# A change to a kernel

A Trainium2 kernel in raw Bass. Each change is traced through the code before it is run; then its result is given, and at the end why.

## The inputs

From the reference program:

~~~python
D_MODEL = 1024
BATCH = 1
SEQ = 256
DEPTH = 2
CHUNK = 64
N_MIXERS = 3
ROPE_THETA = 500000.0
EPS = 1e-6
NEG = -1e30
SWA_HEADS = 16
SWA_KV_HEADS = 2
SWA_HEAD_DIM = 64
SWA_WINDOW = 128
SWA_WINDOW_CHUNKS = SWA_WINDOW // CHUNK
SWA_ROT_DIM = SWA_HEAD_DIM // 4
SWA_QKV_DIM = (SWA_HEADS + 2 * SWA_KV_HEADS) * SWA_HEAD_DIM
SSM_D_INNER = 2 * D_MODEL
SSM_HEAD_DIM = 64
SSM_HEADS = SSM_D_INNER // SSM_HEAD_DIM
SSM_GROUPS = 8
SSM_STATE = 128
SSM_CONV = 4
SSM_BLOCK = CHUNK
SSM_CONV_DIM = SSM_D_INNER + 2 * SSM_GROUPS * SSM_STATE
SSM_IN_DIM = SSM_D_INNER + SSM_CONV_DIM + SSM_HEADS
MLA_HEADS = 16
MLA_Q_RANK = 768
MLA_KV_RANK = 256
MLA_NOPE_DIM = 64
MLA_ROPE_DIM = 32
MLA_V_DIM = 64
MLA_Q_BLOCK = 128
MLA_DOWN_DIM = MLA_Q_RANK + MLA_KV_RANK + MLA_ROPE_DIM
D_FF = 3584
N_EXPERTS = 8
TOP_K = 2
kernel_name = 'hybrid_swa_ssd_mla_moe_trunk'
~~~

The reference program's inputs, by name, type and shape:

~~~text
x: float32 [1, 256, 1024]
positions: int32 [1, 256]
ln_mix: float32 [2, 1024]
ln_ffn: float32 [2, 1024]
ln_final: float32 [1024]
swa_w_qkv: float32 [1, 1024, 1280]
swa_b_qkv: float32 [1, 1280]
swa_sinks: float32 [1, 16]
swa_w_o: float32 [1, 1024, 1024]
ssm_w_in: float32 [1, 1024, 6176]
ssm_conv_w: float32 [1, 4, 4096]
ssm_conv_b: float32 [1, 4096]
ssm_dt_bias: float32 [1, 32]
ssm_a_log: float32 [1, 32]
ssm_d: float32 [1, 32]
ssm_norm: float32 [1, 2048]
ssm_w_out: float32 [1, 2048, 1024]
mla_w_down: float32 [0, 1024, 1056]
mla_q_norm: float32 [0, 768]
mla_kv_norm: float32 [0, 256]
mla_w_uq: float32 [0, 768, 1536]
mla_w_ukv: float32 [0, 256, 2048]
mla_w_o: float32 [0, 1024, 1024]
ffn_w_gu: float32 [1, 1024, 7168]
ffn_w_down: float32 [1, 3584, 1024]
moe_w_router: float32 [1, 1024, 8]
moe_w_gu: float32 [1, 8, 1024, 7168]
moe_w_down: float32 [1, 8, 3584, 1024]
~~~

## The kernel

This version passes the check below. Parts that the changes do not touch are left out, as marked.

~~~python
import math
from contextlib import ExitStack
import numpy as np
import concourse.bass as bass
from concourse import mybir
ALU = mybir.AluOpType
ACT = mybir.ActivationFunctionType
F32 = mybir.dt.float32
F32R = mybir.dt.float32r
I32 = mybir.dt.int32
BF16 = mybir.dt.bfloat16
AXX = mybir.AxisListType.X
AXXY = mybir.AxisListType.XY
P = 128
T = 256
TT = T // P
D = 1024
KD = D // P
# ... lines 19 to 31 left out
KI = DI // P
G, REP, N = 8, 4, 128
# ... lines 34 to 36 left out
E = 8
RING = 6
# ... lines 39 to 52 stand in the diff
    ctx = ExitStack()
    def sb(name, shape, dt=F32):
        align = ALIGN if math.prod(shape[1:]) >= ALIGN // 4 else 32
        return ctx.enter_context(nc.sbuf_tensor(name, shape, dt, align_bytes=align))
    def sem(name):
        return ctx.enter_context(nc.semaphore(name))
    with ctx:
# ... lines 60 to 86 left out
        GR0, SO0, MOE0 = Z0 + 8, Z0 + 8 + 2 * G, Z0 + 8 + 2 * G + KI // 2
# ... lines 88 to 96 left out
        decay_mov, decay_stat, after, ident_r = phase(
            decay_mov=((TT, REP, P), F32R), decay_stat=((2, 3, P), F32R), after=((P,), F32R), ident_r=((P,), F32R))
# ... lines 99 to 102 left out
        chunk_used = sem("chunk_used")
        e_loaded = [sem(f"e_loaded{r}") for r in range(ERING)]
        def loads_until(n):
            return sum(16 * len(stream[m]) for m in range(n % RING, n + 1, RING))
        def chunk(n, w):
            return tuple(v[:, n % SPLIT, 0:SLOT // w * w].rearrange("p (k n) -> p k n", n=w) for v in (w_hi, w_lo))
        h = sb("h", [P, TT, D])
        xs = sb("xs", [P, TT, D])
        ident = sb("ident", [P, P])
# ... lines 112 to 118 stand in the diff
        cwT = sb("cwT", [P, CONV, CT])
        sinks_in = sb("sinks_in", [P, HEADS])
        sinks = sb("sinks", [P, HEADS])
# ... lines 122 to 129 left out
        column = trig[:].rearrange("p a t f -> p (a t f)")
        sm = sb("sm", [P, TT, 4, HEADS])
        dts = sb("dts", [P, 12, 2 * SH])
        rt = sb("rt", [P, 16, TT * E])
        acol = dts[:, 10:12].rearrange("p a b -> p (a b)")
        root_table = sb("root_table", [P, 8])
        zeros = sb("zeros", [P, 512])
        choice = sb("choice", [P, 2, TT, E])
        by_choice = sb("by_choice", [P, 2, TT, E])
# ... lines 139 to 147 stand in the diff
            oT_hi=((PAIRS, T), F32R), bias_q1=((512,), F32), mask_pair=((2 * CH,), BF16))
        oT_lo, = phase(oT_lo=((PAIRS, T), F32R))
# ... lines 150 to 160 left out
        z, _, acc, Xdt, arg, yg_T, sq_acc, XC_last, U = phase(
# ... lines 162 to 168 left out
        m_sg, m_hh, m_hT_a, m_hT_b, xgT, sel_first, logits_T, _, xg, yg, gain_row, cmp8 = phase(
            m_sg=((3, 512), F32), m_hh=((3, 512), F32), m_hT_a=((4, 3, P), F32), m_hT_b=((3, 3, P), F32),
            xgT=((KD, CAP), F32), sel_first=((TT, P), F32), logits_T=((T,), F32), under_xg=((4224,), F32),
            xg=((D,), F32), yg=((D,), F32), gain_row=((D,), F32), cmp8=((2, TT, E * E), F32))
# ... lines 173 to 177 left out
        bank = [ctx.enter_context(nc.psum_tensor(f"bank{i}", [P, 512], F32)) for i in range(8)]
        GATE, UP, DOWN = (0, 1, 2), (3, 4, 5), (6, 7, 5)
        FIRST_AT = [(6, 0), (5, 0), (5, 1), (4, 0), (4, 1), (4, 2), (3, 0), (3, 1)]
# ... lines 181 to 195 stand in the diff
            return (m_hT_a, k // 4, k % 4) if k < 16 else (m_hT_b, (k - 16) // 3, (k - 16) % 3)
        def place_of(head):
            return (head % 2) * PAIRS + head // 2
        x0_loaded, x1_loaded, ident_ready, gains0_loaded, gains0_T = map(
            sem, ("x0_loaded", "x1_loaded", "ident_ready", "gains0_loaded", "gains0_T"))
        gains0_sb, inv_ready = sem("gains0_sb"), sem("inv_ready")
# ... lines 202 to 214 left out
        c_dt, c_nabs, c_e, c_u1, c_ln, c_ea, c_dtA, c_acol, c_z, c_zs = map(
            sem, ("c_dt", "c_nabs", "c_e", "c_u1", "c_ln", "c_ea", "c_dtA", "c_acol", "c_z", "c_zs"))
        c_dt_parts, c_dt_sb = sem("c_dt_parts"), sem("c_dt_sb")
        c_sums, c_sumsT, c_parts, c_stat, c_abx, c_exp0 = map(
            sem, ("c_sums", "c_sumsT", "c_parts", "c_stat", "c_abx", "c_exp0"))
        c_proj, c_u, c_pad, c_conv, c_xc, c_xT, c_cb, c_abc, c_xd, c_exp, c_m, c_y, c_yadd = map(
            sem, ("c_proj", "c_u", "c_pad", "c_conv", "c_xc", "c_xT", "c_cb", "c_abc", "c_xd",
# ... lines 222 to 239 stand in the diff
        block = ctx.enter_context(nc.Block())
        @block.sync
        def _(sp):
            sp.dma_start(gains0[0:16, :], ln_mix.rearrange("l (k p) -> (l k) p", p=P)).then_inc(gains0_loaded, 16)
# ... lines 244 to 264 left out
            def expert_loads(at, e, a, b):
                for c in range(a, b):
                    sp.wait_ge(chunk_used, at * LAYER_CHUNKS + (MOE0 + c - ERING + 1))
                    expert_load(e, c)
            for c in range(RING):
                sp.wait_ge(lo_ready, MOE0 + c - RING + 1)
                expert_load(0, c)
# ... lines 272 to 283 stand in the diff
            sp.wait_ge(out_stored, 16 * TT)
        @block.gpsimd
        def _(pool_e):
            pool_e.memset(ident[:], 0.0)
            pool_e.drain()
            pool_e.affine_select(out=ident[:], in_=ident[:], compare_op=ALU.not_equal, fill=1.0, base=0,
                                 pattern=[[-1, P]], channel_multiplier=1).then_inc(ident_ready, 1)
            pool_e.memset(zeros[:], 0.0).then_inc(zeros_ready, 1)
# ... lines 292 to 295 left out
            pool_e.memset(ones[:], 1.0)
# ... lines 297 to 304 stand in the diff
            pool_e.affine_select(out=tri_lt[:], in_=tri_lt[:], compare_op=ALU.is_ge, fill=0.0, base=-1,
                                 pattern=[[1, P]], channel_multiplier=-1)
            pool_e.affine_select(out=jlt[:], in_=jlt[:], compare_op=ALU.is_ge, fill=0.0, base=-1,
# ... lines 308 to 311 left out
            for dst, a in ((bias_kv, 1024), (bias_q0, 0), (bias_q1, 512)):
                pool_e.dma_start(dst, swa_b_qkv[0, a:a + dst.shape[-1]].partition_broadcast(P)).then_inc(bias_loaded, 16)
            for dst, src in ((sinks_in, swa_sinks), (dtb, ssm_dt_bias), (alog, ssm_a_log), (dsk, ssm_d)):
                pool_e.dma_start(dst[:], src[0].partition_broadcast(P)).then_inc(bc_loaded, 16)
            pool_e.dma_start(rw[:], moe_w_router[0].rearrange("(k p) e -> p k e", p=P)).then_inc(bc_loaded, 16)
# ... lines 317 to 322 stand in the diff
            for i in range(ROUNDS * E * CAP // P):
# ... lines 324 to 334 stand in the diff
                pool_e.wait_ge(c_yTsb, 2 * g + 2)
# ... lines 336 to 339 left out
            pool_e.wait_ge(rows_ready, TT)
            pool_e.wait_ge(r_slots, 1)
            for t in range(TT):
                for i in range(2):
# ... lines 344 to 362 stand in the diff
                act.dma_start(h[:, t], x[0, t * P:(t + 1) * P]).then_inc(loaded, 16)
            for a, src in ((0, ln_ffn), (16, ssm_norm), (32, ssm_conv_b)):
                rows = src.rearrange("l (k p) -> (l k) p", p=P)
                act.dma_start(vecs[a:a + rows.shape[0], :], rows).then_inc(vec_loaded, 16)
# ... lines 367 to 597 left out
            act.wait_ge(r_max, 1)
            act.activation(rt[:, 2], rt[:, 1], ACT.Exp).then_inc(r_exp, 1)
            for k in range(KD):
                act.wait_ge(first_mm, FIRST_DONE[k])
# ... lines 602 to 667 stand in the diff
            act.activation(st[:, 4, 4:6], st[:, 4, 2:4], ACT.Sqrt).then_inc(sqrt_done, 1)
        @block.tensor
        def _(pe):
# ... lines 671 to 894 left out
            for k in range(KD):
                q = 32 * (k % 4)
                ins = pe.matmul(bank[6][q:q + SH, 0:T], dtw[:, k, :], hT[:, k, :], start=(k < 4), stop=(k >= 4),
                                tile_position=(0, q))
# ... lines 899 to 1057 left out
            pe.matmul(counts, ones[:], chosen[:, 1, :], start=False, stop=True).then_inc(r_cnt, 1)
            turn(2, 6)
            pe.wait_ge(sel_ready, 1)
            for k in range(KD):
                for t in range(TT):
                    ins = pe.matmul(first_rows[k], h[:, t, k * P:(k + 1) * P], sel_first[:, t, 0:CAP],
# ... lines 1064 to 1098 stand in the diff
                    ins.then_inc(chunk_used, 1)
# ... lines 1100 to 1163 stand in the diff
                dve.tensor_scalar(src[:, 2:4], src[:, 0:2], 1.0 / n, EPS, ALU.mult, ALU.add).then_inc(var, 1)
# ... lines 1165 to 1243 left out
            inv = inverse(st[:, 0], sqrt_done, 1)
# ... lines 1245 to 1357 left out
            def residual(t, n, ready):
                dve.wait_ge(*ready)
                hh = h[:, t, 512 * n:512 * (n + 1)]
# ... lines 1361 to 1485 left out
            def decay_parts():
# ... lines 1487 to 1498 left out
# ... lines 1499 to 1505 stand in the diff
                dve.tensor_tensor(decay_mov, arg[:, 2, 0:TT].unsqueeze(2).to_broadcast([P, TT, REP, P]),
                                  of_head.unsqueeze(1).unsqueeze(3).to_broadcast([P, TT, REP, P]),
# ... lines 1508 to 1575 left out
            for t in range(TT):
                dve.wait_ge(*((so_first, 1), (chunk_used, SO0 + KI // 2))[t])
                for n in range(2):
                    hh = h[:, t, 512 * n:512 * (n + 1)]
                    dve.scalar_tensor_tensor(hh, bank[2 * t + n][:], i[:, t:t + 1], hh, ALU.mult,
                                             ALU.add).then_inc(h_done, 1)
            r2 = [rt[:, i] for i in range(16)]
            r3 = [rt[:, i].rearrange("p (t e) -> p t e", t=TT) for i in range(16)]
# ... lines 1584 to 1601 left out
            inv = inverse(st[:, 3], sqrt_done, 4)
            dve.wait_ge(column_ready, 1)
            dve.wait_ge(r_cnt, 1)
            dve.scalar_tensor_tensor(rt[:, 11, 0:TT], r3[5][:, :, 0], -FAR, place[:, :, 0], ALU.mult, ALU.add)
            dve.drain()
            for t in range(TT):
# ... lines 1608 to 1633 stand in the diff
            dve.drain()
            dve.tensor_copy(slots_i[:], slots[:]).then_inc(r_slots, 1)
            dve.wait_ge(ffn_gain_loaded, 16)
# ... lines 1637 to 1706 stand in the diff
            i = root(4, D, st[:, 4], var_done, sqrt_done, 1, 5)
            dve.wait_ge(gain_loaded, 16)
# ... lines 1709 to 1727 left out
~~~

## The check

Each version is built for the chip and then run in the instruction-level simulator with its race detector on. The run must end, and the outputs must be finite and agree with the reference within bounds. A version can fail by a data race, a semaphore race, a deadlock, NaN or inf, wrong values, a read of memory that it has not written, or a refusal by the build. The simulator fills memory that was never written with NaN and refuses most reads of bytes that still belong to an earlier tile.

## Change 1, to the kernel above

~~~diff
--- before.py
+++ after.py
@@ -39,14 +39,19 @@
 SPLIT = 3
 FAR = 4096.0
 SLOT = 2048
+QUAD = 32
 CAP = 96
+SMALL = 64
 ROUNDS = -(-T // CAP)
-QUAD = 32
+RANK_AT = (0, 5, 1, 2, 6, 3, 4, 7)
+LARGE = 5
+GROUPS = tuple(CAP // QUAD if r < LARGE else SMALL // QUAD for r in RANK_AT)
+ROUND_ROWS = E * CAP
 BLOCKS = 4
 SETS = ((0, 512), (4 * 512, 384))
 ERING = 12
 LAYER_CHUNKS = 48
-CLEARED = ROUNDS * E * CAP // P + (ROUNDS - 1) * E + 1
+CLEARED = 2 * (ROUNDS * E * CAP // P + 1)
 def build(nc, x, positions, ln_mix, ln_ffn, ln_final, swa_w_qkv, swa_b_qkv, swa_sinks, swa_w_o,
           ssm_w_in, ssm_conv_w, ssm_conv_b, ssm_dt_bias, ssm_a_log, ssm_d, ssm_norm, ssm_w_out,
           ffn_w_gu, ffn_w_down, moe_w_router, moe_w_gu, moe_w_down, out):
@@ -112,7 +117,6 @@
         tri = sb("tri", [P, P])
         tri_lt = sb("tri_lt", [P, P])
         ones = sb("ones", [P, P])
-        first_slot = sb("first_slot", [P, TT, E])
         jlt = sb("jlt", [P, E, E])
         invf = sb("invf", [P, NF])
         vT = sb("vT", [P, P])
@@ -139,9 +143,15 @@
         gates = sb("gates", [P, 2, TT])
         slots = sb("slots", [P, 2, TT])
         slots_i = sb("slots_i", [P, 2, TT], I32)
-        last_i = sb("last_i", [P, 1], I32)
-        xg_rows = nc.dram_tensor("xg_rows", (ROUNDS * E, CAP, D), F32).ap()
-        y_rows = nc.dram_tensor("y_rows", (ROUNDS * E, CAP, D), F32).ap()
+        rounds_i = sb("rounds_i", [P, 1], I32)
+        order_i = sb("order_i", [P, E + 1], I32)
+        rank_at = sb("rank_at", [P, E])
+        base_at = sb("base_at", [P, E])
+        number = sb("number", [P, E])
+        slot_at = sb("slot_at", [P, E])
+        key_bias = sb("key_bias", [P, E])
+        rk = sb("rk", [P, 12, E])
+        xg_rows = nc.dram_tensor("xg_rows", (ROUNDS * E + 1, CAP, D), F32).ap()
         qkv, kd, qT, kT, vmid, prob, pT, oT_hi, bias_q1, mask_pair = phase(
             qkv=((TT, QKV), F32), kd=((TT, KV, 2, HD), F32), qT=((PAIRS, T), F32), kT=((KV, T), F32),
             vmid=((KV * HD,), F32), prob=((TT, HEADS, P), F32), pT=((HEADS, P), F32),
@@ -181,15 +191,27 @@
         FIRST_DONE = (1, 2, 2, 3, 3, 3, 4, 4)
         first_rows = [bank[b][:, P * a:P * a + CAP] for b, a in FIRST_AT]
         logits_T = logits_T[0:96 + E]
-        sel_last = cmp8[:].rearrange("p a t j -> p (a t j)").rearrange("p (t s) -> p t s", t=TT)[:, :, 0:CAP]
-        sel_last_T = zeros[0:CAP, 0:T].rearrange("p (t s) -> p t s", t=TT)
+        diag_slots, diag_gates = (xs[:, 0, 512 * i:512 * (i + 1)].rearrange("p (i t n) -> p i t n", i=2, t=TT) for i in range(2))
+        all_slots, all_gates = (xs[:, 1, 512 * i:512 * (i + 1)].rearrange("p (i t n) -> p i t n", i=2, t=TT) for i in range(2))
+        shares = xs[:, 0, 0:512].rearrange("p (i t n) -> p i t n", i=2, t=TT)
+        shares_T = xs[:, 0, 512:512 + T].rearrange("p (t n) -> p t n", t=TT)
         counts, place = bank[0][:, 0:E], bank[7][:, 0:2 * E].rearrange("p (t e) -> p t e", t=TT)
         def of_part(t, q, part):
             return sm[:, t, q].rearrange("p (a x i) -> p x a i", a=2, x=2)[:, part]
         def inv_of(q):
             return st[:, q, 6:8]
-        def at_quad(i):
-            return slice(i % 4 * QUAD, (i % 4 + 1) * QUAD), i // 4, i // 3, slice(i % 3 * QUAD, (i % 3 + 1) * QUAD)
+        def at_quad(p, i):
+            n = GROUPS[p]
+            return slice(i % 4 * QUAD, (i % 4 + 1) * QUAD), i // 4, i // n, slice(i % n * QUAD, (i % n + 1) * QUAD)
+        def rows_of(p):
+            return GROUPS[p % E] * QUAD
+        def y_before(p):
+            return 2 * sum(GROUPS[:p])
+        def m_y_before(p):
+            return sum(g - 1 for g in GROUPS[:p])
+        def down_groups(p):
+            last = ((12, 13, 14, 15),) if GROUPS[p] == 3 else ((12,), (13,), (14, 15))
+            return tuple((c,) for c in range(8, 12)) + last
         def down_tiles(c):
             return (2 * c, 2) if c < 12 else (c + 12, 1)
         def hidden_tile(k):
@@ -222,18 +244,17 @@
                   "c_exp", "c_m", "c_y", "c_yadd"))
         c_gated, c_sq, c_norm, c_var, c_sqrt, c_yTsb = map(
             sem, ("c_gated", "c_sq", "c_norm", "c_var", "c_sqrt", "c_yTsb"))
-        r_logit, r_max, r_exp, r_sel, r_cnt, r_passes, r_slots = map(
-            sem, ("r_logit", "r_max", "r_exp", "r_sel", "r_cnt", "r_passes", "r_slots"))
+        r_logit, r_max, r_exp, r_sel, r_cnt, r_rounds, r_order, r_slots = map(
+            sem, ("r_logit", "r_max", "r_exp", "r_sel", "r_cnt", "r_rounds", "r_order", "r_slots"))
         rwg_ready, column_ready, so_first, raw_T, r_mm, r_sb, sel_ready, first_mm = map(
             sem, ("rwg_ready", "column_ready", "so_first", "raw_T", "r_mm", "r_sb", "sel_ready", "first_mm"))
-        last_ready, last_T, last_sb, back_mm, h_final, sq_final, y_added = map(
-            sem, ("last_ready", "last_T", "last_sb", "back_mm", "h_final", "sq_final",
-                  "y_added"))
+        shares_ready, diag_ready, spread_mm, spread_sb, back_mm, h_added, sq_final = map(
+            sem, ("shares_ready", "diag_ready", "spread_mm", "spread_sb", "back_mm", "h_added", "sq_final"))
         rows_ready, rows_sent, xg_loaded, xg_T, xg_sb = map(
             sem, ("rows_ready", "rows_sent", "xg_loaded", "xg_T", "xg_sb"))
-        m_silu, m_h, m_T, m_Tsb, m_y, y_act, y_dve, y_stored, y_got_in = map(
-            sem, ("m_silu", "m_h", "m_T", "m_Tsb", "m_y", "y_act", "y_dve", "y_stored", "y_got_in"))
-        y_free, zeros_ready, rows_cleared = map(sem, ("y_free", "zeros_ready", "rows_cleared"))
+        m_silu, m_h, m_T, m_Tsb, m_y, y_act, y_dve = map(
+            sem, ("m_silu", "m_h", "m_T", "m_Tsb", "m_y", "y_act", "y_dve"))
+        zeros_ready, rows_cleared = map(sem, ("zeros_ready", "rows_cleared"))
         out_ready, out_stored = map(sem, ("out_ready", "out_stored"))
         ffn_gain_loaded, gain_loaded = map(sem, ("ffn_gain_loaded", "gain_loaded"))
         hT_his, hT_los, o_los, f_This, c_yThi = map(sem, ("hT_his", "hT_los", "o_los", "f_This", "c_yThi"))
@@ -272,12 +293,16 @@
             for c in range(RING, ERING):
                 sp.wait_ge(chunk_used, MOE0 + (c - RING) % SPLIT - SPLIT + 1)
                 expert_load(0, c)
-            sp.wait_ge(r_passes, 1)
-            last = sp.value_load(last_i[0:1, 0:1], min_val=E - 1, max_val=ROUNDS * E - 1)
+            sp.wait_ge(r_order, 1)
+            rounds = sp.value_load(rounds_i[0:1, 0:1], min_val=1, max_val=ROUNDS)
+            last = sp.snap(rounds * E - 1, min_val=E - 1, max_val=ROUNDS * E - 1)
             with sp.Fori(0, last) as it:
-                expert_loads(it, it % E, ERING, LAYER_CHUNKS)
-                expert_loads(it + 1, (it + 1) % E, 0, ERING)
-            expert_loads(last, E - 1, ERING, LAYER_CHUNKS)
+                here = sp.value_load(order_i[0:1, bass.ds(it % E, 1)], min_val=0, max_val=E - 1)
+                expert_loads(it, here, ERING, LAYER_CHUNKS)
+                following = sp.value_load(order_i[0:1, bass.ds(it % E + 1, 1)], min_val=0, max_val=E - 1)
+                expert_loads(it + 1, following, 0, ERING)
+            final = sp.value_load(order_i[0:1, E - 1:E], min_val=0, max_val=E - 1)
+            expert_loads(last, final, ERING, LAYER_CHUNKS)
             for t in range(TT):
                 sp.wait_ge(out_ready, t + 1)
                 sp.dma_start(out[0, t * P:(t + 1) * P], xs[:, t]).then_inc(out_stored, 16)
@@ -297,8 +322,6 @@
             pool_e.memset(jlt[:], 1.0)
             for i in range(NF):
                 pool_e.memset(invf[:, i:i + 1], float(np.float32(THETA ** (-2.0 * i / ROT))))
-            pool_e.iota(first_slot[:], [[0, TT], [CAP, E]], base=0, channel_multiplier=0,
-                        allow_small_or_imprecise_dtypes=True)
             pool_e.drain()
             pool_e.affine_select(out=tri[:], in_=tri[:], compare_op=ALU.is_ge, fill=0.0, base=0,
                                  pattern=[[1, P]], channel_multiplier=-1)
@@ -317,6 +340,15 @@
             pool_e.dma_start(dtw[:], block_of(ssm_w_in[0], 0, KD, C0 + G * N, SH)).then_inc(dtw_loaded, 16)
             pool_e.wait_ge(zeros_ready, 1)
             pool_e.wait_ge(f_gate, 1)
+            pool_e.iota(base_at[:], [[CAP, E]], base=0, channel_multiplier=0, allow_small_or_imprecise_dtypes=True)
+            pool_e.iota(number[:], [[1, E]], base=0, channel_multiplier=0, allow_small_or_imprecise_dtypes=True)
+            pool_e.iota(slot_at[:], [[CAP, E]], base=0, channel_multiplier=1, allow_small_or_imprecise_dtypes=True)
+            pool_e.iota(key_bias[:], [[-1, E]], base=0, channel_multiplier=0, allow_small_or_imprecise_dtypes=True)
+            for p, rank in enumerate(RANK_AT):
+                pool_e.memset(rank_at[:, p:p + 1], float(rank))
+            pool_e.drain()
+            pool_e.memset(key_bias[:, 0:1], FAR)
+            pool_e.drain()
             pool_e.iota(column, [[1, P]], base=-int(FAR), channel_multiplier=0,
                         allow_small_or_imprecise_dtypes=True).then_inc(column_ready, 1)
             xg_flat = xg_rows.rearrange("i p d -> (i p) d")
@@ -324,11 +356,10 @@
                 for a in range(2):
                     pool_e.dma_start(xg_flat[i * P:(i + 1) * P, 512 * a:512 * (a + 1)], zeros[:]
                                      ).then_inc(rows_cleared, 16)
-            for i in range(E - 1, ROUNDS * E):
-                for a in range(2):
-                    pool_e.dma_start(y_rows[i][:, 512 * a:512 * (a + 1)], zeros[0:CAP, :]
-                                     ).then_inc(rows_cleared, 16)
-            pool_e.wait_ge(rows_cleared, 2 * CLEARED * 16)
+            for a in range(2):
+                pool_e.dma_start(xg_rows[ROUNDS * E][:, 512 * a:512 * (a + 1)], zeros[0:CAP, :]
+                                 ).then_inc(rows_cleared, 16)
+            pool_e.wait_ge(rows_cleared, CLEARED * 16)
             pool_e.wait_ge(c_pad, 1)
             pool_e.memset(sq_acc, 0.0)
             for g in range(G):
@@ -344,19 +375,6 @@
                     pool_e.indirect_dma_start(xg_rows.rearrange("i p d -> (i p) d"),
                                               bass.IndirectOffsetOnAxis(slots_i[:, i, t:t + 1], 0),
                                               xs[:, t], None).then_inc(rows_sent, 16)
-            pool_e.wait_ge(r_passes, 1)
-            last = pool_e.value_load(last_i[0:1, 0:1], min_val=E - 1, max_val=ROUNDS * E - 1)
-            pool_e.sem_inc(y_free, 1)
-            with pool_e.Fori(0, last) as it:
-                pool_e.wait_ge(y_stored, it * 16 + 16)
-                pool_e.sem_inc(y_free, 1)
-            for i in range(2):
-                if i == 1:
-                    pool_e.wait_ge(y_added, TT)
-                for t in range(TT):
-                    pool_e.indirect_dma_start(xs[:, t], None, y_rows.rearrange("i p d -> (i p) d"),
-                                              bass.IndirectOffsetOnAxis(slots_i[:, i, t:t + 1], 0)
-                                              ).then_inc(y_got_in, 16)
         @block.scalar
         def _(act):
             for t, loaded in enumerate((x0_loaded, x1_loaded)):
@@ -602,66 +620,60 @@
                 ins = act.activation(xgT[:, k], first_rows[k], ACT.Copy, scale=vT[:, 24 + k:25 + k])
                 if k % 4 == 3:
                     ins.then_inc(xg_sb, 1)
-            act.wait_ge(r_passes, 1)
-            last = act.value_load(last_i[0:1, 0:1], min_val=E - 1, max_val=ROUNDS * E - 1)
             act.sem_inc(y_act, 6)
             act.activation(root_table[:, 6:7], ones[:, 6:7], ACT.Silu)
-            def expert(it, is_last):
+            act.wait_ge(rows_ready, TT)
+            act.dma_start(gain_row, ln_final.partition_broadcast(P)).then_inc(gain_loaded, 16)
+            act.wait_ge(r_rounds, 1)
+            rounds = act.value_load(rounds_i[0:1, 0:1], min_val=1, max_val=ROUNDS)
+            def expert(it, p):
                 def gate(s, w):
-                    act.wait_ge(chunk_used, it * LAYER_CHUNKS + (MOE0 + 16 * s + 8))
+                    act.wait_ge(chunk_used, it * (E * LAYER_CHUNKS) + (MOE0 + p * LAYER_CHUNKS + 16 * s + 8))
                     if s == 1:
-                        act.wait_ge(m_h, 2 * it + 1)
-                    for b in range(3):
+                        act.wait_ge(m_h, it * (2 * E) + (2 * p + 1))
+                    for b in range(GROUPS[p]):
                         ins = act.activation(m_sg[:, b, 0:w], bank[GATE[b]][:, 0:w], ACT.Silu)
                     ins.then_inc(m_silu, 1)
                 def hidden_T(s, banks):
-                    act.wait_ge(m_T, 2 * it + s + 1)
+                    act.wait_ge(m_T, it * (2 * E) + (2 * p + s + 1))
                     n = SETS[s][1] // P
-                    for b in range(3):
+                    for b in range(GROUPS[p]):
                         ins = act.activation(m_hTs[s][:, :, b], bank[banks[b]][:, 0:n * P].rearrange("p (a n) -> p a n", a=n),
                                              ACT.Copy)
                     ins.then_inc(m_Tsb, 1)
+                rows = rows_of(p + 1)
                 gate(0, 512)
-                if not is_last:
+                if p == 0:
                     act.wait_ge(rows_sent, 16 * 2 * TT)
-                    act.dma_start(xg[0:CAP], xg_rows[it + 1]).then_inc(xg_loaded, 16)
+                act.dma_start(xg[0:rows], xg_rows[it * E + (p + 1)][0:rows]).then_inc(xg_loaded, 16)
                 hidden_T(0, UP)
                 gate(1, 384)
                 hidden_T(1, GATE)
-                if is_last:
-                    act.wait_ge(last_T, 1)
-                    act.activation(sel_last_T, bank[UP[0]][0:CAP, 0:T].rearrange("p (t s) -> p t s", t=TT), ACT.Copy
-                                   ).then_inc(last_sb, 1)
+                if p == E - 1:
                     load_roots(4)
-                else:
-                    for i in range(2):
-                        act.wait_ge(xg_T, it * 2 + (i + 1))
-                        act.activation(xgT[:, 4 * i:4 * i + 4],
-                                       bank[UP[i]][:].rearrange("p (a n) -> p a n", a=4)[:, :, 0:CAP],
-                                       ACT.Copy).then_inc(xg_sb, 1)
-                for b in range(3):
-                    if b < 2:
-                        act.wait_ge(m_y, it * 2 + (b + 1))
+                for i in range(2):
+                    act.wait_ge(xg_T, it * (2 * E) + (2 * p + i + 1))
+                    act.activation(xgT[:, 4 * i:4 * i + 4, 0:rows],
+                                   bank[UP[i]][:].rearrange("p (a n) -> p a n", a=4)[:, :, 0:rows],
+                                   ACT.Copy).then_inc(xg_sb, 1)
+                for b in range(GROUPS[p]):
+                    if b < GROUPS[p] - 1:
+                        act.wait_ge(m_y, it * m_y_before(E) + (m_y_before(p) + b + 1))
                     else:
-                        act.wait_ge(chunk_used, it * LAYER_CHUNKS + (MOE0 + LAYER_CHUNKS))
-                    if b == 0:
-                        act.wait_ge(y_free, it + 1)
+                        act.wait_ge(chunk_used, it * (E * LAYER_CHUNKS) + (MOE0 + (p + 1) * LAYER_CHUNKS))
+                    if b == 0 and p > 0:
+                        act.wait_ge(back_mm, it * (2 * TT * E) + 2 * TT * p)
                     for q in (2, 3):
-                        quad, _, d, rows = at_quad(4 * b + q)
-                        act.activation(yg[rows, d * 256:(d + 1) * 256], bank[DOWN[b]][quad, 0:256], ACT.Copy
+                        quad, _, d, at = at_quad(p, 4 * b + q)
+                        act.activation(yg[at, d * 256:(d + 1) * 256], bank[DOWN[b]][quad, 0:256], ACT.Copy
                                        ).then_inc(y_act, 1)
-                if not is_last:
-                    act.wait_ge(y_act, it * 6 + 12)
-                    act.wait_ge(y_dve, it * 6 + 12)
-                    act.dma_start(y_rows[it], yg[0:CAP]).then_inc(y_stored, 16)
-            with act.Fori(0, last) as it:
-                expert(it, False)
-            act.wait_ge(rows_ready, TT)
-            act.dma_start(gain_row, ln_final.partition_broadcast(P)).then_inc(gain_loaded, 16)
-            expert(last, True)
+            with act.Fori(0, rounds) as it:
+                for p in range(E):
+                    expert(it, p)
+                act.wait_ge(back_mm, it * (2 * TT * E) + 2 * TT * E)
             for n in range(2):
                 for t in range(TT):
-                    act.wait_ge(h_final, 2 * n + t + 1)
+                    act.wait_ge(h_added, rounds * (2 * TT * E) + (2 * n + t + 1))
                     act.activation(xs[:, t, 512 * n:512 * (n + 1)], h[:, t, 512 * n:512 * (n + 1)], ACT.Square,
                                    accum_out=rt[:, 12, 2 * n + t:2 * n + t + 1]).then_inc(sq_final, 1)
             act.wait_ge(var_done, 5)
@@ -1064,35 +1076,45 @@
                                     start=(t == 0), stop=(t == TT - 1))
                 if k in (0, 2, 5, 7):
                     ins.then_inc(first_mm, 1)
-            pe.wait_ge(r_passes, 1)
-            last = pe.value_load(last_i[0:1, 0:1], min_val=E - 1, max_val=ROUNDS * E - 1)
-            def expert(it, is_last):
+            pe.wait_ge(r_rounds, 1)
+            rounds = pe.value_load(rounds_i[0:1, 0:1], min_val=1, max_val=ROUNDS)
+            def expert(it, p):
+                groups = GROUPS[p]
                 def have_e(c):
-                    pe.wait_ge(e_loaded[c % ERING], it * (LAYER_CHUNKS // ERING * 16) + 16 * (c // ERING + 1))
+                    each = LAYER_CHUNKS // ERING * 16
+                    pe.wait_ge(e_loaded[c % ERING], it * (E * each) + (p * each + 16 * (c // ERING + 1)))
                 def rows_T():
-                    pe.wait_ge(xg_loaded, it * 16 + 16)
+                    n = rows_of(p + 1)
                     for k in range(KD):
-                        ins = pe.transpose(bank[UP[k // 4]][:, k % 4 * P:k % 4 * P + CAP], xg[0:CAP, k * P:(k + 1) * P],
-                                           ident[0:CAP, 0:CAP])
+                        ins = pe.transpose(bank[UP[k // 4]][:, k % 4 * P:k % 4 * P + n], xg[0:n, k * P:(k + 1) * P],
+                                           ident[0:n, 0:n])
                         if k % 4 == 3:
                             ins.then_inc(xg_T, 1)
-                def shares_T():
-                    pe.wait_ge(last_ready, 1)
-                    for t in range(TT):
-                        ins = pe.transpose(bank[UP[0]][0:CAP, t * P:(t + 1) * P], sel_last[:, t], ident[:])
-                    ins.then_inc(last_T, 1)
+                def rows_back(t):
+                    for n in range(2):
+                        for q in range(4):
+                            quad = slice(q * QUAD, (q + 1) * QUAD)
+                            ins = pe.matmul(bank[DOWN[n]][quad, 0:512], shares_T[0:rows_of(p - 1), t, quad],
+                                            yg[0:rows_of(p - 1), 512 * n:512 * (n + 1)], start=True, stop=True,
+                                            tile_position=(0, q * QUAD))
+                        ins.then_inc(back_mm, 1)
+                def spread():
+                    pe.wait_ge(diag_ready, it + 1)
+                    for b, diag in ((6, diag_slots), (7, diag_gates)):
+                        ins = pe.matmul(bank[b][:], ones[:], diag.rearrange("p i t n -> p (i t n)"), start=True, stop=True)
+                    ins.then_inc(spread_mm, 1)
                 def hidden_T(s, banks):
-                    pe.wait_ge(m_h, 2 * it + s + 1)
-                    for b in range(3):
+                    pe.wait_ge(m_h, it * (2 * E) + (2 * p + s + 1))
+                    for b in range(groups):
                         for a in range(SETS[s][1] // P):
                             ins = pe.transpose(bank[banks[b]][:, a * P:(a + 1) * P], m_hh[:, b, a * P:(a + 1) * P], ident[:])
                     ins.then_inc(m_T, 1)
                 def up_or_gate(c, s, banks):
                     w, k = SETS[s][1], c % 8
                     have_e(c)
-                    for b in range(3):
+                    for b in range(groups):
                         for q in range(4):
-                            quad, _, block_n, rows = at_quad(4 * b + q)
+                            quad, _, block_n, rows = at_quad(p, 4 * b + q)
                             ins = pe.matmul(bank[banks[b]][quad, 0:w], xgT[:, k, rows],
                                             e_ring[:, c % ERING, block_n * w:(block_n + 1) * w],
                                             start=(k == 0), stop=(k == KD - 1), tile_position=(0, q * QUAD))
@@ -1100,64 +1122,76 @@
                 def down(chunks):
                     for c in chunks:
                         have_e(32 + c)
-                    for b in range(3):
+                    for b in range(groups):
                         if chunks[0] == 0 and b == 2:
-                            pe.wait_ge(m_h, 2 * it + 2)
+                            pe.wait_ge(m_h, it * (2 * E) + (2 * p + 2))
                         for c in chunks:
                             k0, k_n = down_tiles(c)
                             for k in range(k0, k0 + k_n):
                                 hT_at, block_k, a = hidden_tile(k)
                                 for q in range(4):
-                                    quad, _, d, rows = at_quad(4 * b + q)
-                                    i = block_k * 3 * QUAD + rows.start
+                                    quad, _, d, rows = at_quad(p, 4 * b + q)
+                                    i = block_k * groups * QUAD + rows.start
                                     ins = pe.matmul(bank[DOWN[b]][quad, 0:256],
                                                     hT_at[:, a, i // P, i % P:i % P + QUAD],
                                                     e_ring[:, (32 + c) % ERING, (k - k0) * D + d * 256:(k - k0) * D + (d + 1) * 256],
                                                     start=(k == 0), stop=(k == KF - 1), tile_position=(0, q * QUAD))
-                            if b == 2:
+                            if b == groups - 1:
                                 ins.then_inc(chunk_used, 1)
-                        if chunks[-1] == 15 and b < 2:
+                        if chunks[-1] == 15 and b < groups - 1:
                             ins.then_inc(m_y, 1)
                 for k in range(KD):
                     if k % 4 == 0:
-                        pe.wait_ge(xg_sb, it * 2 + (k // 4 + 1))
+                        pe.wait_ge(xg_sb, it * (2 * E) + (2 * p + k // 4 + 1))
+                    if k == 3:
+                        pe.wait_ge(y_act, it * y_before(E) + (6 + y_before(p)))
+                        pe.wait_ge(y_dve, it * y_before(E) + (6 + y_before(p)))
+                    if p > 0 and k == 3:
+                        pe.wait_ge(shares_ready, it * E + p)
+                    if p > 0 and k in (3, 5):
+                        pe.wait_ge(h_added, it * (2 * TT * E) + (2 * TT * p + k - 3))
                     up_or_gate(k, 0, GATE)
-                pe.wait_ge(y_act, it * 6 + 6)
-                pe.wait_ge(y_dve, it * 6 + 6)
+                    if p > 0 and k in (3, 5):
+                        rows_back(k // 2 - 1)
                 for k in range(KD):
                     up_or_gate(8 + k, 0, UP)
-                pe.wait_ge(m_silu, 2 * it + 1)
+                pe.wait_ge(m_silu, it * (2 * E) + (2 * p + 1))
                 for k in range(KD):
                     if k == 4:
                         hidden_T(0, UP)
                     up_or_gate(16 + k, 1, GATE)
-                pe.wait_ge(m_Tsb, 2 * it + 1)
+                if p == 0:
+                    spread()
+                pe.wait_ge(m_Tsb, it * (2 * E) + (2 * p + 1))
                 for k in range(KD):
                     up_or_gate(24 + k, 1, UP)
+                if p == 0:
+                    pe.wait_ge(spread_sb, it + 1)
+                else:
+                    pe.wait_ge(h_added, it * (2 * TT * E) + (2 * TT * p + 2 * TT))
                 down((0, 1))
                 down((2,))
                 down((3,))
+                pe.wait_ge(xg_loaded, it * (16 * E) + 16 * (p + 1))
                 hidden_T(1, GATE)
-                if is_last:
-                    shares_T()
-                else:
-                    rows_T()
+                rows_T()
                 for c in range(4, 8):
                     down((c,))
-                pe.wait_ge(m_Tsb, 2 * it + 2)
-                for c in range(8, 12):
-                    down((c,))
-                down((12, 13, 14, 15))
-            with pe.Fori(0, last) as it:
-                expert(it, False)
-            expert(last, True)
-            pe.wait_ge(last_sb, 1)
-            for n in range(2):
-                pe.wait_ge(y_dve, last * 6 + (10, 12)[n])
-                pe.wait_ge(y_act, last * 6 + (8, 12)[n])
-                for t in range(TT):
-                    pe.matmul(bank[2 * n + t][:], sel_last_T[:, t], yg[0:CAP, 512 * n:512 * (n + 1)], start=True,
-                              stop=True).then_inc(back_mm, 1)
+                pe.wait_ge(m_Tsb, it * (2 * E) + (2 * p + 2))
+                for chunks in down_groups(p):
+                    down(chunks)
+            with pe.Fori(0, rounds) as it:
+                for p in range(E):
+                    expert(it, p)
+                pe.wait_ge(xg_sb, it * (2 * E) + (2 * E + 2))
+                pe.wait_ge(shares_ready, it * E + E)
+                for n in range(2):
+                    pe.wait_ge(y_dve, it * y_before(E) + (6 + y_before(E - 1) + 2 * n + 2))
+                    pe.wait_ge(y_act, it * y_before(E) + (6 + y_before(E - 1) + 2 * n + 2))
+                    for t in range(TT):
+                        pe.matmul(bank[2 * n + t][:], shares_T[0:rows_of(E - 1), t], yg[0:rows_of(E - 1), 512 * n:512 * (n + 1)],
+                                  start=True, stop=True).then_inc(back_mm, 1)
+                pe.wait_ge(h_added, it * (2 * TT * E) + (2 * TT * E + 2 * TT))
         @block.vector
         def _(dve):
             def variance(n, src, var):
@@ -1499,7 +1533,7 @@
                 dve.drain()
                 dve.tensor_copy(ident_r, ident[:])
                 dve.tensor_scalar(after, tri_lt[:], -float(2 ** 100), None, ALU.mult)
-                dve.wait_ge(rows_cleared, 2 * CLEARED * 16)
+                dve.wait_ge(rows_cleared, CLEARED * 16)
                 dve.tensor_scalar(decay_of, left, bot, top, ALU.mult, ALU.add)
                 dve.tensor_scalar(arg[:, 2, 0:TT], left[:, 0:TT], top, not_bot, ALU.mult, ALU.add)
                 dve.drain()
@@ -1608,26 +1642,58 @@
                 ins = dve.tensor_scalar(sel_first[:, t, 0:CAP], column[:, 0:CAP], rt[:, 11, t:t + 1], inv[:, t:t + 1], ALU.is_equal,
                                         ALU.mult)
             ins.then_inc(sel_ready, 1)
+            dve.wait_ge(r_cnt, 2)
+            key, rank, small, reach, reach2, over, base, step = (rk[:, i] for i in range(8))
+            rank_is = cmp8[:, 0].rearrange("p t j -> p (t j)")[:, 0:E * E].rearrange("p (e j) -> p e j", e=E)
+            based = cmp8[:, 0].rearrange("p t j -> p (t j)")[:, E * E:2 * E * E].rearrange("p (e j) -> p e j", e=E)
+            taken = cmp8[:, 1].rearrange("p t j -> p (t j)")[:, 0:E * E].rearrange("p (e j) -> p e j", e=E)
+            dve.scalar_tensor_tensor(key, counts, float(E), key_bias[:], ALU.mult, ALU.add)
             dve.tensor_reduce(rt[:, 7, 0:TT], r3[0], AXX, ALU.max)
+            dve.drain()
+            dve.tensor_tensor(rank_is, key.unsqueeze(1).to_broadcast([P, E, E]), key.unsqueeze(2).to_broadcast([P, E, E]),
+                              ALU.is_gt)
+            dve.tensor_tensor(r3[1], r3[0], rt[:, 7, 0:TT].unsqueeze(2).to_broadcast([P, TT, E]), ALU.subtract)
+            dve.drain()
+            dve.tensor_reduce(rank, rank_is, AXX, ALU.add)
+            dve.tensor_tensor(r3[1], r3[1], inv.unsqueeze(2).to_broadcast([P, TT, E]), ALU.mult).then_inc(r_max, 1)
+            dve.drain()
+            dve.tensor_scalar(small, rank, LARGE - 0.5, float(CAP - SMALL), ALU.is_gt, ALU.mult)
             for i in range(2):
                 dve.tensor_scalar(choice[:, i], r3[3], float(i), None, ALU.is_equal)
             dve.drain()
-            dve.tensor_tensor(r3[1], r3[0], rt[:, 7, 0:TT].unsqueeze(2).to_broadcast([P, TT, E]), ALU.subtract)
-            dve.wait_ge(r_cnt, 2)
-            dve.tensor_reduce(rt[:, 9, 0:1], counts, AXX, ALU.max)
-            for i, r in enumerate((6, 13)):
-                dve.tensor_scalar(r3[r], place, (i + 1) * CAP - 0.5, float((E - 1) * CAP), ALU.is_gt, ALU.mult)
-            dve.drain()
-            dve.tensor_tensor(r3[1], r3[1], inv.unsqueeze(2).to_broadcast([P, TT, E]), ALU.mult).then_inc(r_max, 1)
-            for i in range(2):
-                dve.tensor_scalar(rt[:, 9, 3 + i:4 + i], rt[:, 9, 0:1], (i + 1) * CAP + 0.5, float(E), ALU.is_gt, ALU.mult)
-            dve.tensor_tensor(r3[6], r3[6], first_slot[:], ALU.add)
-            dve.tensor_tensor(r3[13], r3[13], place, ALU.add)
-            dve.drain()
-            dve.tensor_tensor(rt[:, 9, 1:2], rt[:, 9, 3:4], rt[:, 9, 4:5], ALU.add)
-            dve.tensor_tensor(r3[6], r3[6], r3[13], ALU.add)
-            dve.drain()
-            dve.tensor_scalar(last_i[:], rt[:, 9, 1:2], float(E - 1), None, ALU.add).then_inc(r_passes, 1)
+            dve.tensor_tensor(reach, counts, small, ALU.add)
+            dve.tensor_tensor(r3[6], place, small.unsqueeze(1).to_broadcast([P, TT, E]), ALU.add)
+            dve.drain()
+            dve.tensor_tensor(reach2, reach, small, ALU.add)
+            dve.tensor_scalar(over, reach, CAP + 0.5, None, ALU.is_gt)
+            dve.drain()
+            dve.scalar_tensor_tensor(over, reach2, 2 * CAP + 0.5, over, ALU.is_gt, ALU.add)
+            dve.drain()
+            dve.tensor_reduce(rk[:, 8, 0:1], over, AXX, ALU.max)
+            dve.drain()
+            dve.tensor_scalar(rounds_i[:], rk[:, 8, 0:1], 1.0, None, ALU.add).then_inc(r_rounds, 1)
+            dve.tensor_tensor(rank_is, rank.unsqueeze(2).to_broadcast([P, E, E]), rank_at[:].unsqueeze(1).to_broadcast([P, E, E]),
+                              ALU.is_equal)
+            dve.tensor_tensor(r3[13], r3[6], small.unsqueeze(1).to_broadcast([P, TT, E]), ALU.add)
+            dve.drain()
+            dve.tensor_tensor(taken, rank_is.rearrange("p e j -> p j e"), number[:].unsqueeze(1).to_broadcast([P, E, E]),
+                              ALU.mult)
+            dve.tensor_tensor(based, rank_is, base_at[:].unsqueeze(1).to_broadcast([P, E, E]), ALU.mult)
+            dve.drain()
+            dve.tensor_reduce(rk[:, 9], taken, AXX, ALU.add)
+            dve.tensor_reduce(base, based, AXX, ALU.add)
+            dve.tensor_scalar(r2[6], r2[6], CAP - 0.5, None, ALU.is_gt)
+            dve.tensor_scalar(step, small, float(ROUND_ROWS - CAP), None, ALU.add)
+            dve.drain()
+            dve.tensor_copy(order_i[:, 0:E], rk[:, 9])
+            dve.tensor_copy(order_i[:, E:E + 1], rk[:, 9, 0:1]).then_inc(r_order, 1)
+            dve.scalar_tensor_tensor(r2[6], r2[13], 2 * CAP - 0.5, r2[6], ALU.is_gt, ALU.add)
+            dve.tensor_tensor(r3[9], place, base.unsqueeze(1).to_broadcast([P, TT, E]), ALU.add)
+            dve.drain()
+            dve.tensor_tensor(r3[6], r3[6], step.unsqueeze(1).to_broadcast([P, TT, E]), ALU.mult)
+            dve.drain()
+            dve.tensor_tensor(r3[6], r3[6], r3[9], ALU.add)
+            dve.drain()
             dve.tensor_tensor(by_choice[:], choice[:], r3[6].unsqueeze(1).to_broadcast([P, 2, TT, E]), ALU.mult)
             dve.drain()
             dve.tensor_reduce(slots[:], by_choice[:], AXX, ALU.add)
@@ -1637,70 +1703,76 @@
             for t in range(TT):
                 dve.scalar_tensor_tensor(xs[:, t], h[:, t], inv[:, t:t + 1], gain_row, ALU.mult,
                                          ALU.mult).then_inc(rows_ready, 1)
-            dve.wait_ge(r_passes, 1)
-            last = dve.value_load(last_i[0:1, 0:1], min_val=E - 1, max_val=ROUNDS * E - 1)
-            def shares():
-                dve.wait_ge(r_exp, 1)
-                dve.tensor_tensor(r2[4], r2[2], r2[5], ALU.mult)
-                dve.drain()
-                dve.tensor_reduce(rt[:, 8, 0:TT], r3[4], AXX, ALU.add)
-                dve.drain()
-                dve.reciprocal(rt[:, 8, 0:TT], rt[:, 8, 0:TT])
-                dve.tensor_tensor(by_choice[:], choice[:], r3[4].unsqueeze(1).to_broadcast([P, 2, TT, E]), ALU.mult)
-                dve.drain()
-                dve.tensor_reduce(gates[:], by_choice[:], AXX, ALU.add)
-                dve.tensor_tensor(rt[:, 13, 0:TT], r3[4][:, :, E - 1], rt[:, 8, 0:TT], ALU.mult)
-                dve.tensor_scalar(rt[:, 9, 2:3], rt[:, 9, 1:2], float(CAP), (E - 1) * CAP + FAR, ALU.mult, ALU.add)
-                dve.drain()
-                dve.tensor_tensor(gates[:], gates[:], rt[:, 8, 0:TT].unsqueeze(1).to_broadcast([P, 2, TT]), ALU.mult)
-                dve.tensor_scalar(rt[:, 14, 0:TT], r3[6][:, :, E - 1], rt[:, 9, 2:3], None, ALU.subtract)
-                dve.drain()
-                for t in range(TT):
-                    ins = dve.tensor_scalar(sel_last[:, t], column[:, 0:CAP], rt[:, 14, t:t + 1], rt[:, 13, t:t + 1],
-                                            ALU.is_equal, ALU.mult)
-                ins.then_inc(last_ready, 1)
-            def rows_added(i, t):
-                dve.wait_ge(y_got_in, 16 * TT * (i + 1))
-                dve.scalar_tensor_tensor(h[:, t], xs[:, t], gates[:, i, t:t + 1], h[:, t], ALU.mult,
-                                         ALU.add).then_inc(y_added, 1)
+            dve.wait_ge(r_exp, 1)
+            dve.tensor_tensor(r2[4], r2[2], r2[5], ALU.mult)
+            dve.drain()
+            dve.tensor_reduce(rt[:, 8, 0:TT], r3[4], AXX, ALU.add)
+            dve.drain()
+            dve.reciprocal(rt[:, 8, 0:TT], rt[:, 8, 0:TT])
+            dve.tensor_tensor(by_choice[:], choice[:], r3[4].unsqueeze(1).to_broadcast([P, 2, TT, E]), ALU.mult)
+            dve.drain()
+            dve.tensor_reduce(gates[:], by_choice[:], AXX, ALU.add)
+            dve.drain()
+            dve.tensor_tensor(gates[:], gates[:], rt[:, 8, 0:TT].unsqueeze(1).to_broadcast([P, 2, TT]), ALU.mult)
             dve.sem_inc(y_dve, 6)
-            def expert(it, is_last):
+            dve.sem_inc(h_added, 2 * TT)
+            dve.wait_ge(r_rounds, 1)
+            rounds = dve.value_load(rounds_i[0:1, 0:1], min_val=1, max_val=ROUNDS)
+            def spread(it):
+                dve.wait_ge(rows_sent, 16 * 2 * TT)
+                for i in range(2):
+                    for t in range(TT):
+                        dve.tensor_scalar(diag_slots[:, i, t], ident[:], slots[:, i, t:t + 1], None, ALU.mult)
+                        ins = dve.tensor_scalar(diag_gates[:, i, t], ident[:], gates[:, i, t:t + 1], None, ALU.mult)
+                ins.then_inc(diag_ready, 1)
+                dve.wait_ge(spread_mm, it + 1)
+                for b, at in ((6, all_slots), (7, all_gates)):
+                    ins = dve.tensor_copy(at.rearrange("p i t n -> p (i t n)"), bank[b][:])
+                ins.then_inc(spread_sb, 1)
+                dve.tensor_scalar(slots[:], slots[:], -float(ROUND_ROWS), None, ALU.add)
+                dve.drain()
+            def shares_of(p):
+                rows = slice(0, rows_of(p))
+                dve.scalar_tensor_tensor(shares[rows], all_slots[rows], slot_at[rows, p:p + 1], all_gates[rows],
+                                         ALU.is_equal, ALU.mult)
+                dve.drain()
+                dve.tensor_tensor(shares_T[rows], shares[rows, 0], shares[rows, 1], ALU.add).then_inc(shares_ready, 1)
+            def added(it, p, n, t, b):
+                dve.wait_ge(back_mm, it * (2 * TT * E) + (2 * TT * p + b + 1))
+                hh = h[:, t, 512 * n:512 * (n + 1)]
+                dve.tensor_tensor(hh, hh, bank[(2 * n + t) if p == E - 1 else DOWN[n]][:], ALU.add).then_inc(h_added, 1)
+            def expert(it, p):
                 def hidden(s, w):
-                    dve.wait_ge(chunk_used, it * LAYER_CHUNKS + (MOE0 + 16 * s + 16))
-                    dve.wait_ge(m_silu, 2 * it + s + 1)
+                    dve.wait_ge(chunk_used, it * (E * LAYER_CHUNKS) + (MOE0 + p * LAYER_CHUNKS + 16 * s + 16))
+                    dve.wait_ge(m_silu, it * (2 * E) + (2 * p + s + 1))
                     if s == 1:
-                        dve.wait_ge(m_T, 2 * it + 1)
-                    for b in range(3):
+                        dve.wait_ge(m_T, it * (2 * E) + (2 * p + 1))
+                    for b in range(GROUPS[p]):
                         ins = dve.tensor_tensor(m_hh[:, b, 0:w], m_sg[:, b, 0:w], bank[UP[b]][:, 0:w], ALU.mult)
                     ins.then_inc(m_h, 1)
-                if is_last:
-                    shares()
-                    rows_added(0, 0)
+                if p > 0:
+                    for t in range(TT):
+                        for n in range(2):
+                            added(it, p - 1, n, t, 2 * t + n)
                 hidden(0, 512)
-                if is_last:
-                    rows_added(0, 1)
+                if p == 0:
+                    spread(it)
                 hidden(1, 384)
-                if is_last:
+                shares_of(p)
+                for b in range(GROUPS[p]):
+                    if b < GROUPS[p] - 1:
+                        dve.wait_ge(m_y, it * m_y_before(E) + (m_y_before(p) + b + 1))
+                    else:
+                        dve.wait_ge(chunk_used, it * (E * LAYER_CHUNKS) + (MOE0 + (p + 1) * LAYER_CHUNKS))
+                    for q in (0, 1):
+                        quad, _, d, rows = at_quad(p, 4 * b + q)
+                        dve.tensor_copy(yg[rows, d * 256:(d + 1) * 256], bank[DOWN[b]][quad, 0:256]).then_inc(y_dve, 1)
+            with dve.Fori(0, rounds) as it:
+                for p in range(E):
+                    expert(it, p)
+                for n in range(2):
                     for t in range(TT):
-                        rows_added(1, t)
-                for b in range(3):
-                    if b < 2:
-                        dve.wait_ge(m_y, it * 2 + (b + 1))
-                    else:
-                        dve.wait_ge(chunk_used, it * LAYER_CHUNKS + (MOE0 + LAYER_CHUNKS))
-                    if b == 0:
-                        dve.wait_ge(y_free, it + 1)
-                    for q in (0, 1):
-                        quad, _, d, rows = at_quad(4 * b + q)
-                        dve.tensor_copy(yg[rows, d * 256:(d + 1) * 256], bank[DOWN[b]][quad, 0:256]).then_inc(y_dve, 1)
-            with dve.Fori(0, last) as it:
-                expert(it, False)
-            expert(last, True)
-            for n in range(2):
-                for t in range(TT):
-                    dve.wait_ge(back_mm, 2 * n + t + 1)
-                    hh = h[:, t, 512 * n:512 * (n + 1)]
-                    dve.tensor_tensor(hh, hh, bank[2 * n + t][:], ALU.add).then_inc(h_final, 1)
+                        added(it, E - 1, n, t, 2 * n + t)
             dve.wait_ge(sq_final, 4)
             dve.tensor_tensor(st[:, 4, 0:2], rt[:, 12, 0:2], rt[:, 12, 2:4], ALU.add)
             dve.drain()
~~~

### Trace

1. Hunks in order.
- Constants: `SMALL`, `RANK_AT`, `LARGE`, `GROUPS` = (3,2,3,3,2,3,3,2), `CLEARED` = 2*(18+1) = 38.
- Tiles: `first_slot`, `last_i`, `y_rows` go. `rounds_i`, `order_i`, five [P,E] tables and `rk` come. `xg_rows` has 25 blocks.
- Views: `diag_*`, `all_*`, `shares`, `shares_T` over `xs`; `at_quad` takes p.
- Semaphores: `r_rounds`, `r_order`, `shares_ready`, `diag_ready`, `spread_mm`, `spread_sb`, `h_added` come; the `y_stored` family goes.
- Sync: expert number read from `order_i`.
- Pool: new iotas, fewer clears, no gather back.
- Scalar, tensor, vector: a loop over rounds with eight unrolled experts; expert output returns to `h` by matmul in banks 6, 7, or 0 to 3 at a round's end.
- Vector: ranking, slots, gates before the loop.

2. Ranking. `key` = 8*count - e, with 4096 for expert 0 against at most 2048, so keys differ and expert 0 has rank 0. `RANK_AT[0]` = 0, hence the preloads `expert_load(0, c)` remain right. `rank_is` compares key[j] > key[e] and reduces over j. Five ranks get 96 rows, three get 64. `small` = 32 gives thresholds 64 and 128 through `reach` and `reach2`. A rank-5 expert has four larger experts besides the forced one, so its count is at most 512/5 = 102, under 192; a large expert's 256 is under 288. Step 672 + small moves an overflow to the next round's 768-row block. Slots are right.

3. Are the small vector dependencies ordered? `small`, `reach`, `over`, `rank`, `based`, `step` and `r2[6]` each have a `drain` between writer and reader. `cmp8` holds 64+64 elements in row 0 and 64 in row 1: no overlap. Pool drains the tables before the `column_ready` increment that vector waits on.

4. PSUM inputs. `counts` in bank 0 is last read before `r_rounds`, which PE waits on. `place` in bank 7 is read after `r_rounds`, in `r3[9]`. Bank 7 is first rewritten by `spread()`, which waits on `diag_ready`, issued later by vector. Closed.

5. Sync loop. One round: last = 7. Trip 0 loads chunks 12 to 47 of order[0], then 0 to 11 of order[1]; trip 6 ends on order[7]; `final` takes order[7]. For more rounds, trip 7 reads `order_i[8]`, a copy of order[0]. In bounds.

6. Counts. y per engine: 2 per group, 42 per round, start 6; PE at p=1 waits 12, and expert 0 gives 6. `m_y` per round is 13 = sum(g-1). For two groups `down_groups` ends (12),(13),(14,15), still 16 `chunk_used`, one per chunk. `xg_sb` starts at 2; the tail waits 18 = 2+16. `xg_loaded` gives 16 per expert; the last load in round 3 reads block 24, which the two extra clears fill.

7. `h_added` starts at 4 by `sem_inc`. Expert p, k=3 waits 4p: 4 + 4(p-1). k=5 waits 4p+2, after both t=0 adds have read banks 6 and 7. Before `down((0, 1))` the wait is 4p+4. Round total 28+4 = 32, matching `back_mm`. The scalar engine's waits 32*rounds+1..4 match the tail adds, whose order 2n+t agrees on both engines.

8. Can `yg` be overwritten while `rows_back` reads it? Scalar waits `back_mm` 4p for p>0; vector has already waited the same in `added`. For p=0 of a later round scalar's round-end wait covers it. Closed.

9. `xs` overlays. `diag_*` waits `rows_sent` 64, so the scatter has read `xs`. `shares` overlays `diag_slots` only after `spread_mm`. `shares_T` for p is written after vector saw `back_mm` 4p. Final Squares: n=1, t=0 writes `xs[:,0,512:1024]`, while the last matmul reads `shares_T[:,1]` at 640:768. The `h_added` wait alone would not cover that matmul. It is covered by `act.wait_ge(back_mm, it * (2 * TT * E) + 2 * TT * E)` at the end of the scalar loop.

10. Bank reuse. `spread()` uses 6 and 7 after the k=3 y waits and `spread_sb` precedes `down`. `rows_T` uses 3 and 4 after `m_h`. The tail uses 0 to 3 after `m_Tsb` and `xg_sb`, and the next round waits for all tail adds. Scalar and vector read a shared DOWN bank in different quadrants, which the Trainium skill's PSUM page allows.

11. Two-group layout: b=0 holds i 0 to 3, d 0 and 1, so 512 columns of 64 rows. Tail n=0 needs 6+38+2 from each engine, n=1 two more. `rows_of` bounds every operand; no unwritten partition enters a contraction.

12. Is `gates` ordered? The last `dve.tensor_tensor(gates[:], ...)` has no drain before `diag_gates` reads it as a pointer scalar. Between lie `value_load`, waits on PE and scalar, and three `hidden(0, 512)` multiplies. The Trainium skill's VectorE page measures that one intervening DVE op removes the stale read, so the value is right. Whether the race detector demands an explicit drain here cannot be settled from the lines; it is the main remaining risk.

13. Deadlock. PE at diag_ready needs vector past `hidden(0)`, which needs chunk 16 and `m_silu`, already given. Vector at `spread_mm` needs only PE's chunk 24. `rows_sent` comes from Pool after `r_slots`, before any loop. Scalar's early `rows_ready` wait depends only on vector work ahead of `r_exp`. No cycle.

14. Operands: `rows_back` contracts 64 or 96 rows at tile (0, 32q) into matching quadrants, F32, 512 columns, one bank. Vector reads one PSUM input per instruction, and SBUF pairs start at partition 0. `load_roots(4)` now runs each round; its body is left out.

15. Weighing. Arithmetic, counts and overlays all close. The riskiest new access is the final Square over `shares_T`, closed by the round-end `back_mm` wait. What remains is the undrained `gates` read, a possible race report, and unseen `load_roots`. The forecast is that it passes.

Verdict before the run: it passes the check (chance of passing: 66 in 100).

### Result

The version failed with a data race.

~~~text
RaceCondition: Single-core race (core 0)
READ(gates) without proper synchronization with prior op WRITE(gates) which is DVE instruction #532, but this READ is only synchronized with DVE instructions through #531.
Prior Instruction I-12709 : DVE TensorTensor out=[dt.float32@gates_set:[[4, 128], [1, 4]]] in=[dt.float32@gates_set:[[4, 128], [1, 4]], dt.float32@rt_set+128:[[256, 128], [0, 2], [1, 2]]] op=AluOpType.mult 
Current Instruction I-12742 : DVE TensorScalarPtr out=[dt.float32@xs_set+512:[[2048, 128], [1, 128]]] in=[dt.float32@ident_set:[[128, 128], [1, 128]], dt.float32@gates_set:[[4, 128], [1, 1]]] op0=AluOpType.mult reverse0=False op1=AluOpType.bypass reverse1=False apply_transpose=False is_tensor_scalar_addr=False is_scalar_tensor_tensor=False is_tensor_tensor_scan=False negate_second_output=False 
~~~

## Trying a fix

Step 12 of the trace names this access. In the message, DVE #532 (I-12709) is the final multiply into `gates`; I-12742 is the `diag_gates` multiply in `spread`, whose synchronization reaches only #531. A repair owes a `dve.drain()` after that write, once, before the loop.

~~~diff
--- before.py
+++ after.py
@@ -1715,4 +1715,5 @@
             dve.drain()
             dve.tensor_tensor(gates[:], gates[:], rt[:, 8, 0:TT].unsqueeze(1).to_broadcast([P, 2, TT]), ALU.mult)
+            dve.drain()
             dve.sem_inc(y_dve, 6)
             dve.sem_inc(h_added, 2 * TT)
~~~

The drain finishes the write of `gates` before any pointer-scalar read in any round, since `gates` is not written again. It changes no semaphore count and no space. The other printed vector dependencies, `slots`, `all_slots`, `shares` and the repeated adds into `h`, each have a drain between writer and reader. What remains is a fault hidden behind the first, likely in the later overlays of `xs` or in the left-out `load_roots`; a pass is more probable. Chance of passing: 77 in 100.

The patched version passed the check.

The run confirms that one drain, executed once, supplies the missing order; the patched version was not run on a chip. It adds real order rather than hiding the pair from the check: the pipeline empties before any later read. The two vector `sem_inc` operations now follow that drain. No part of the change is given up, and the printed code shows no other place to mend.

## Why change 1 failed

The rule that decides the case shows in the message: a vector read needs synchronization with the earlier vector write, and for such a pair the race detector counts neither queue order nor intervening work as such. In the kernel before the change, `shares()` had a drain after the same multiply, ahead of `rows_added`. The change removed it with that code.

On a chip, only the checker likely objects. Four vector operations lie between: three `hidden` multiplies and the first `diag_slots` product. The Trainium skill's VectorE page reports that one intervening operation removed the stale read, and also that AWS's compiler treats such a pair as needing a semaphore. This pair was not run on a chip.

The trace in hindsight. Step 12 found the exact pair, then set it aside: the value was judged right because of intervening operations, and the detector's demand was said not to be settled by the lines. A measurement of staleness on a chip does not answer the checker's criterion, which concerns only synchronization.

The printed code gave strong evidence. Step 3 itself had found a `drain` between each dependent vector pair it examined, and the removed `shares()` shows one after this very multiply. Comparing that block with its replacement would have shown the missing line and moved the forecast towards failure.

Step 12 also counts only the three `hidden` multiplies; the first `diag_slots` operation makes four. The waits in between include the one on Pool's `rows_sent`, which the step leaves out, as well as those on PE and scalar. None of the waits is met by an increment attached to the `gates` write.

The other recounted figures hold: 38 clears, 42 `y` increments per engine, 13 `m_y`, 32 `h_added` and 32 `back_mm` per round. The patched version leaves all of them as they were.

To carry over. When a change moves a vector computation out of a removed block, check that the drain after its last write moved with it, or that other synchronization, such as a wait on an increment attached to that write, orders the later read; intervening vector operations may keep the value right on a chip, but this race detector does not count them as ordering.
